# A change to a kernel

A Trainium2 kernel in Tile. Each change is traced through the code before it is run; then its result is given, and at the end why.

## The inputs

From the reference program:

~~~python
D_MODEL = 1024
BATCH = 1
SEQ = 1024
DEPTH = 2
DEC_BATCH = 8
DEC_SEQ = 1
PAST_LEN = 1024
PAGE_SIZE = 128
N_EVEN = (DEPTH + 1) // 2
N_ODD = DEPTH // 2
EPS = 1e-6
CONV_K = 4
ATT_HEADS = 8
ATT_HD = 64
ATT_W = ATT_HEADS * ATT_HD
ROT_DIM = ATT_HD // 4
ROPE_THETA = 500000.0
DILATION_PATTERNS = ((128, 1), (512, 4), (2048, 16))
WIN_MAX = max(w for w, _ in DILATION_PATTERNS)
SSD_HEADDIM = 64
SSD_INNER = D_MODEL
SSD_HEADS = SSD_INNER // SSD_HEADDIM
SSD_GROUPS = 2
SSD_STATE = 128
SSD_CHUNK = 128
SSD_CONV_CH = SSD_INNER + 2 * SSD_GROUPS * SSD_STATE
EVEN_SPLITS = (ATT_W, ATT_W, ATT_W, ATT_W, SSD_INNER, SSD_CONV_CH, SSD_HEADS)
EVEN_IN = sum(EVEN_SPLITS)
EVEN_MIX = ATT_W + SSD_INNER
MLSTM_INNER = 2 * D_MODEL
MLSTM_HEADS = 8
MLSTM_HD = MLSTM_INNER // MLSTM_HEADS
MLSTM_CHUNK = 128
ODD_SPLITS = (MLSTM_INNER, MLSTM_INNER, MLSTM_INNER, MLSTM_INNER, MLSTM_HEADS, MLSTM_HEADS, MLSTM_INNER)
ODD_IN = sum(ODD_SPLITS)
~~~

The reference program's inputs, by name, type and shape:

~~~text
x_prompt: float32 [1, 1024, 1024]
x_sample: float32 [8, 1, 1024]
cache_attn_k: float32 [1, 8, 1024, 8, 64]
cache_attn_v: float32 [1, 8, 1024, 8, 64]
state_ssd_conv: float32 [1, 8, 3, 1536]
state_ssd: float32 [1, 8, 16, 64, 128]
state_mlstm_conv: float32 [1, 8, 3, 4096]
state_mlstm_c: float32 [1, 8, 8, 256, 256]
state_mlstm_n: float32 [1, 8, 8, 256]
state_mlstm_m: float32 [1, 8, 8]
norm_w: float32 [2, 1024]
final_norm_w: float32 [1024]
w_in_even: float32 [1, 1024, 4624]
w_out_even: float32 [1, 1536, 1024]
ssd_conv_w: float32 [1, 4, 1536]
ssd_conv_b: float32 [1, 1536]
ssd_dt_bias: float32 [1, 16]
ssd_a_log: float32 [1, 16]
ssd_d: float32 [1, 16]
ssd_norm_w: float32 [1, 1024]
w_in_odd: float32 [1, 1024, 10256]
w_out_odd: float32 [1, 2048, 1024]
mlstm_conv_w: float32 [1, 4, 4096]
mlstm_conv_b: float32 [1, 4096]
mlstm_igate_b: float32 [1, 8]
mlstm_fgate_b: float32 [1, 8]
mlstm_norm_w: float32 [1, 2048]
~~~

## The kernel

This version passes the check below. Parts that the changes do not touch are left out, as marked.

~~~python
from collections import deque
from contextlib import ExitStack
import concourse.bass as bass
from concourse import mybir
F32 = mybir.dt.float32
F32R = mybir.dt.float32r
AF = mybir.ActivationFunctionType
ALU = mybir.AluOpType
AX = mybir.AxisListType
PSUM = bass.MemoryType.PSUM
DRAM = bass.MemoryType.DRAM
T = 1032
NP = 1024
NS = 8
CH = 344
W1 = 388
VC = 258
KB = 3
SLABS0 = 15
SLABS1 = 15
PS_MM = 3
EPS = 1e-6
PIECES = ((0, 128), (128, 128), (256, 256), (512, 520))
LOG1P = [1.0, 1.0 / 3, 1.0 / 5, 1.0 / 7, 1.0 / 9, 1.0 / 11, 1.0 / 13, 1.0 / 15]
def body(ctx, tc, I, O):
    nc = tc.nc
    V, A, G, PE = nc.vector, nc.scalar, nc.gpsimd, nc.tensor
    mult, add, sub, mx, mn = ALU.mult, ALU.add, ALU.subtract, ALU.max, ALU.min
    load = nc.sync.dma_start
    store = nc.sync.dma_start
    def pool(name, bufs=1, stack=ctx, **kw):
        return stack.enter_context(tc.tile_pool(name=name, bufs=bufs, **kw))
    gcst = pool("gcst")
    smg = pool("smg", 2)
    xpool = pool("xpool", 16)
    rawp = pool("rawp", 3)
    tmpp = pool("tmpp", 4)
    ps = pool("ps", 4, space=PSUM)
    dr = pool("dr", 1, space=DRAM)
    cur = {}
    def scope(tag, slabs):
        st = ctx.enter_context(ExitStack())
        cur["stack"] = st
        cur["cst"] = pool("cst" + tag, 1, st)
        cur["sm"] = pool("sm" + tag, 2, st)
        cur["slab"] = pool("slab" + tag, slabs, st)
        return st
    def S(name, dt=F32):
        return cur["slab"].tile([128, 1040], dt, tag="S", name=name)
    def XS(name, dt=F32R):
        return xpool.tile([128, 1040], dt, tag="X", name=name)
    def EP(name, dt=F32):
        return cur["ep"].tile([128, 1040], dt, tag="E", name=name)
    def SM(name, shape, bufs=2, dt=F32):
        return cur["sm"].tile(shape, dt, tag=name, name=name, bufs=bufs)
    def R(name, shape, bufs=2):
        return SM(name, shape, bufs, F32R)
    def MM(name="mm"):
        return ps.tile([128, 512], F32, tag="mm", name=name, bufs=PS_MM)
    def X(name="ax"):
        return ps.tile([128, 512], F32, tag="ax", name=name, bufs=8 - PS_MM)
    def TMP(name="tmp"):
        return tmpp.tile([128, 520], F32, tag="tmp", name=name)
    def D(name, shape):
        return dr.tile(shape, F32, name=name)
    def C(name, shape, src=None, p=None):
        t = (p or cur["cst"]).tile(shape, F32, name=name)
        if src is not None:
            load(t, src)
        return t
    def split(hi, lo, src, eng=V):
        A.copy(hi, src)
        eng.tensor_tensor(lo, src, hi.bitcast(F32), sub)
    def wsplit(src, n, th, tl, eng=V):
        raw = rawp.tile([128, 1040], F32, tag="raw", name="raw")
        load(raw[:, :n], src)
        split(th[:, :n], tl[:, :n], raw[:, :n], eng)
        return th, tl
    def mm3(out, terms):
        n = 3 * len(terms)
        i = 0
        for ah, al, bh, bl in terms:
            for l, r in ((ah, bh), (ah, bl), (al, bh)):
                PE.matmul(out, l, r, start=i == 0, stop=i == n - 1)
                i += 1
    class Weights:
        def __init__(self, srcs, engs=(V,), first=()):
            self.engs = deque(engs)
            self.first = deque(first)
            self.srcs = deque(srcs)
            self.ready = deque()
        def fetch(self):
            if self.srcs:
                src, n = self.srcs.popleft()
                p = cur["w"]
                th = p.tile([128, 1024], F32R, tag="wh", name="wh")
                tl = p.tile([128, 1024], F32R, tag="wl", name="wl")
                eng = self.first.popleft() if self.first else self.engs[0]
                self.ready.append(wsplit(src, n, th, tl, eng))
                self.engs.rotate(-1)
        def next(self, ahead=1):
            while len(self.ready) <= ahead and self.srcs:
                self.fetch()
            return self.ready.popleft()
    def proj_c(w, xh, xl, c):
        p = MM("pf")
        cs = slice(c * CH, (c + 1) * CH)
        terms = []
        for k in range(8):
            ws = slice(k * 128, (k + 1) * 128)
            terms.append((w[0][:, ws], w[1][:, ws], xh[k][:, cs], xl[k][:, cs]))
        mm3(p[:, :CH], terms)
        return p
    layer0 = scope("0", SLABS0)
    xs0 = []
    def x_load(c0, n):
        kk = 1024 // min(n, 512)
        tiles = [S(f"x{c0}").rearrange("p (j t) -> p j t", j=kk)[:, :, :n] if n == 520 else S(f"x{c0}")[:, : kk * n].rearrange("p (j t) -> p j t", j=kk) for _ in range(8 // kk)]
        for j, t in enumerate(tiles):
            load(t, I["xT"][:, j * kk : j * kk + kk, c0 : c0 + n])
        xs0.append(lambda k: tiles[k // kk][:, k % kk])
    x_load(*PIECES[0])
    ident = C("ident", [128, 128], I["ident"], gcst)
    normw = C("normw", [128, 2, 8], I["normw"], gcst)
    ones = C("ones", [128, 128], None, gcst)
    G.memset(ones, 1.0)
    mhalf = C("mhalf", [128, 16], None, gcst)
    G.memset(mhalf, -0.5)
    def blocks(n):
        w = 65 if n == 260 else 128
        return w, [(o, min(w, n - o)) for o in range(0, n, w)]
    def stat_r(accs, n, scale, post):
        p = X("pst")
        r = smg.tile([128, 8], F32, tag="str", name="str")
        w, bl = blocks(n)
        for j, (o, m) in enumerate(bl):
            for i, acc in enumerate(accs):
                PE.matmul(p[:m, j : j + 1], acc[:, o : o + m], ones[:, 0:1], start=i == 0, stop=i == len(accs) - 1)
        nb = n // w
        for m, js in ((w, slice(0, nb)), (n % w, slice(nb, nb + 1))):
            if m:
                rs = r[:m, js]
                V.tensor_scalar(rs, p[:m, js], scale, EPS, mult, add)
                G.tensor_tensor(rs, rs, mhalf[:m, js], ALU.pow)
                if post != 1.0:
                    V.tensor_scalar(rs, rs, post, None, mult)
        return r
    def r_bcast(r, n):
        out = []
        for j, (o, m) in enumerate(blocks(n)[1]):
            if o % 512 == 0:
                p = X("prb")
                out.append((o, min(512, n - o), p))
            dg = smg.tile([128, 128], F32, tag="dg", name="dg")
            V.tensor_scalar(dg[:m, :m], ident[:m, :m], r[:m, j : j + 1], None, mult)
            PE.matmul(p[:, o % 512 : o % 512 + m], ones[:m, :], dg[:m, :m], start=True, stop=True)
        return out
    def hsum(acc, src, first, dve=False):
        q = acc if first else TMP("sq")[:, : src.shape[-1]]
        if dve:
            V.tensor_tensor(q, src, src, mult)
        else:
            A.activation(q, src, AF.Square)
        if not first:
            V.tensor_tensor(acc, acc, q, add)
    def scaled(t, src, wcol, pbs):
        for o, w, p in pbs:
            V.scalar_tensor_tensor(t[:, o : o + w], src[:, o : o + w], wcol, p[:, :w], mult, mult)
    def sink(src, wcol, pbs, hi, lo, eng=V, xs=None):
        scaled(src, src, wcol, pbs)
        split(hi, lo, src, eng)
        if xs is not None:
            split(xs[:, 0:8], xs[:, 8:16], src[:, 512:520])
    def pairs(tiles):
        return lambda k, c0, w: tiles[k // 2][:, (k % 2) * 520 + c0 : (k % 2) * 520 + c0 + w]
    def gate_c(w, xh, xl, c, dst):
        p = proj_c(w, xh, xl, c)
        th = TMP("gth")
        A.activation(th[:, :CH], p[:, :CH], AF.Tanh, scale=0.5)
        V.scalar_tensor_tensor(dst, th[:, :CH], 1.0, p[:, :CH], add, mult)
    def conv_c(w, xh, xl, c, raw, samp):
        p = proj_c(w, xh, xl, c)
        if c < 2:
            A.copy(raw[:, 3 + c * CH : 3 + (c + 1) * CH], p[:, :CH])
        else:
            A.copy(raw[:, 3 + 2 * CH : 3 + NP], p[:, : CH - 8])
            V.tensor_copy(samp, p[:, CH - 8 : CH])
    def conv_tail(raw, o, w4, b1, tail):
        V.tensor_scalar(o[:, :NP], raw[:, 0:NP], w4[:, 0:1], b1, mult, add)
        for j in range(1, 4):
            V.scalar_tensor_tensor(o[:, :NP], raw[:, j : j + NP], w4[:, j : j + 1], o[:, :NP], mult, add)
        G.tensor_scalar(tail, raw[:, NP : NP + 3], 1.0, None, mult)
        A.activation(raw[:, :NP], o[:, :NP], AF.Tanh)
        V.scalar_tensor_tensor(o[:, :NP], raw[:, :NP], 1.0, o[:, :NP], add, mult)
    def conv_raw(raw=None):
        raw = S("craw") if raw is None else raw
        G.memset(raw[:, 0:3], 0.0)
        return raw
    def conv_sample(raws, hist, w, b, n, outconv):
        y = SM("csy", [128, n, 8], 1)
        t = SM("cst", [128, n, 8], 1)
        def wb(j):
            return w[:, :, j : j + 1].broadcast_to([128, n, 8])
        V.tensor_tensor(y, hist[:, :, 0, :], wb(0), mult)
        for j in range(1, 4):
            src = hist[:, :, j, :] if j < 3 else raws
            V.tensor_tensor(t, src, wb(j), mult)
            V.tensor_tensor(y, y, t, add)
        V.tensor_tensor(y, y, b.unsqueeze(2).broadcast_to([128, n, 8]), add)
        A.activation(t, y, AF.Tanh)
        V.scalar_tensor_tensor(t, t, 1.0, y, add, mult)
        store(outconv[:, :, 0:2, :], hist[:, :, 1:3, :])
        store(outconv[:, :, 2, :], raws)
        return t
    def softplus_neg(x, n, neg):
        sp = TMP("sp")
        a, e, u = (sp[:, j * 144 : j * 144 + n] for j in range(3))
        A.activation(e, x, AF.Abs)
        A.activation(e, e, AF.Exp, scale=-1.0)
        V.tensor_scalar(a, e, 2.0, None, add)
        V.reciprocal(a, a)
        V.tensor_tensor(e, e, a, mult)
        V.tensor_tensor(u, e, e, mult)
        V.tensor_scalar(a, u, LOG1P[7], None, mult)
        for c in LOG1P[6:0:-1]:
            V.scalar_tensor_tensor(a, a, c, u, add, mult)
        V.scalar_tensor_tensor(a, a, LOG1P[0], e, add, mult)
        if neg:
            V.tensor_scalar(x, x, 0.0, None, mn)
            V.scalar_tensor_tensor(x, a, -2.0, x, mult, add)
        else:
            V.tensor_scalar(x, x, 0.0, None, mx)
            V.scalar_tensor_tensor(x, a, 2.0, x, mult, add)
    xh = [XS(f"xh{k}") for k in range(8)]
    xl = [XS(f"xl{k}") for k in range(8)]
    w1stack = ctx.enter_context(ExitStack())
    w1p = pool("w1p", 5, w1stack)
    def w1_fetch(g, j):
        th = w1p.tile([128, 2 * W1], F32R, tag="w1h", name="w1h")
        tl = w1p.tile([128, 2 * W1], F32R, tag="w1l", name="w1l")
        return wsplit(I["w1"][g, j], 2 * W1, th, tl, (V, G)[j % 2])
    w1q = deque((g, j) for g in range(4) for j in range(4))
    w1r = deque()
    bg = deque()
    def bpump(n):
        for _ in range(n):
            if bg:
                bg.popleft()()
    def xn0_piece(i, c0, n):
        cs = slice(c0, c0 + n)
        box = {}
        def square(k):
            x = xs0[i](k)
            if i == 0:
                if k < 2:
                    box.setdefault("acc", []).append(TMP("acc")[:, :n])
                hsum(box["acc"][k % 2], x, k < 2, k % 2 == 1)
                return
            if k == 0:
                box["acc"] = [TMP("acc")[:, :n]]
            hsum(box["acc"][0], x, k == 0)
        def stat():
            box["r"] = stat_r(box["acc"], n, 1.0 / 1024, 1.0)
        def bcast():
            box["p"] = r_bcast(box["r"], n)
        def out(k):
            sink(xs0[i](k), normw[:, 0, k : k + 1], box["p"], xh[k][:, cs], xl[k][:, cs], (V, G)[k % 2])
        bg.extend(lambda k=k: square(k) for k in range(8))
        bg.extend([stat, bcast])
        bg.extend(lambda k=k: out(k) for k in range(8))
    for i, (c0, n) in enumerate(PIECES):
        xn0_piece(i, c0, n)
    bpump(8)
    for _ in range(2):
        w1r.append(w1_fetch(*w1q.popleft()))
    x_load(*PIECES[1])
    for _ in range(2):
        w1r.append(w1_fetch(*w1q.popleft()))
    for p in PIECES[2:]:
        x_load(*p)
    bpump(10)
    blkT = C("blkT", [16, 128], I["blkT"], gcst)
    tri = C("tri", [128, 128], I["tri"], gcst)
    fnw = C("fnw", [128, 8], I["fnw"], gcst)
    rot_c = C("rot_c", [128, 9, 16], I["rot_c"])
    rot_s = C("rot_s", [128, 9, 16], I["rot_s"])
    amask = S("amask")
    load(amask[:, :512], I["amask"])
    dtr = C("dtr", [128, 9, 16])
    G.memset(dtr, 0.0)
    scw = C("scw", [128, 12, 4], I["scw"])
    scb = C("scb", [128, 12], I["scb"])
    G.tensor_scalar(scw, scw, 0.5, None, mult)
    G.tensor_scalar(scb, scb, 0.5, None, mult)
    dsk = C("dsk", [128, 8], I["dsk"])
    snw = C("snw", [128, 8], I["snw"])
    qd = D("qd", [8, 512])
    kd = D("kd", [8, 512])
    vd = D("vd", [8, 512])
    ad = D("ad", [4, 128, NP])
    zd = D("zd", [12, 128, T])
    qT = [None] * 4
    kT = [None] * 4
    vt = [None] * 4
    side = deque()
    def pump(n=1):
        for _ in range(n):
            if side:
                side.popleft()()
    att_state = {}
    vc = [None] * 4
    vcd = [D(f"vcd{g}", [1024, 128]) for g in range(4)]
    def att_load(g):
        vv = vt[g][:, :1024].rearrange("p (b f) -> p b f", b=8)
        store(vcd[g].rearrange("(b p) f -> p b f", p=128), vv)
        store(O["av"].rearrange("(b p) f -> p b f", p=128)[:, :, g * 128 : g * 128 + 128], vv)
        vc[g] = S("vc")
        load(vc[g][:, :1024].rearrange("p (b q) -> p b q", b=2), vcd[g].rearrange("(b p r) f -> p b (r f)", b=2, r=4))
    def att_block(b, j):
        if j < 4:
            i = 4 * b + j
            n = 128 if i == 0 else 256
            return slice(128 * i, 128 * i + 128), slice(128 * i + 128 - n, 128 * i + 128), n, amask[:, 256 - n : 256]
        r = j - 4
        n = 128 * (b + 1)
        return slice(512 * b + r, 512 * b + 512, 4), slice(r, 512 * (b + 1), 4), n, amask[:, 512 - n : 512]
    def att_a(u, g, b, j):
        if j == 0:
            u["s"] = SM("ast", [128, 2, 4, 2, 2])
            u["P"] = []
        if j % 4 == 0:
            u["P"].append([S("P"), S("P")])
        qs, ks, n, mask = att_block(b, j)
        kind, x = divmod(j, 4)
        pp = []
        for h in range(2):
            hs = slice(h * 64, h * 64 + 64)
            p = X("pS")
            PE.matmul(p[:, :n], qT[g][hs, qs], kT[g][hs, ks], start=True, stop=True)
            pp.append(p)
        for h in range(2):
            P = u["P"][kind][h][:, x * 256 : x * 256 + n]
            st = u["s"][:, kind, x, h]
            V.tensor_tensor_reduce(P, pp[h][:, :n], mask, scale=1.0, scalar=1e30, op0=add, op1=mn, accum_out=st[:, 0:1])
            A.activation(P, P, AF.Exp, bias=st[:, 0:1], scale=-1.0, accum_out=st[:, 1:2])
    def att_x(u, g, b):
        own = u["s"]
        oth = u["o"] = SM("aot", [128, 2, 4, 2, 2])
        dst = D(f"sx{g}{b}", [2, 512, 4])
        store(dst[0].rearrange("(i p) v -> p i v", p=128), own[:, 0].rearrange("p i h v -> p i (h v)"))
        store(dst[1].rearrange("(p r) v -> p r v", r=4), own[:, 1].rearrange("p i h v -> p i (h v)"))
        load(oth[:, 0].rearrange("p i h v -> p i (h v)"), dst[1].rearrange("(i p) v -> p i v", p=128))
        load(oth[:, 1].rearrange("p i h v -> p i (h v)"), dst[0].rearrange("(p r) v -> p r v", r=4))
    def att_f(u, g, b):
        own, oth = (t.rearrange("p k i h v -> p (k i h) v") for t in (u["s"], u["o"]))
        t = SM("aft", [128, 4, 16])
        V.tensor_tensor(t[:, 2], own[:, :, 0], oth[:, :, 0], mn)
        V.tensor_tensor(t[:, 0], t[:, 2], own[:, :, 0], sub)
        V.tensor_tensor(t[:, 1], t[:, 2], oth[:, :, 0], sub)
        A.activation(t[:, 0:2], t[:, 0:2], AF.Exp)
        V.tensor_tensor(t[:, 2], t[:, 0], own[:, :, 1], mult)
        V.tensor_tensor(t[:, 3], t[:, 1], oth[:, :, 1], mult)
        V.tensor_tensor(t[:, 2], t[:, 2], t[:, 3], add)
        V.reciprocal(t[:, 2], t[:, 2])
        V.tensor_tensor(t[:, 0], t[:, 0], t[:, 2], mult)
        u["f"] = t[:, 0].rearrange("p (k i h) -> p k i h", k=2, h=2)
    def att_b(u, g, b, j):
        kind, x = divmod(j, 4)
        _, _, n, _ = att_block(b, j)
        if j == 0:
            u["po"] = X("pO")
        po = u["po"]
        pt = X("pT")
        for h in range(2):
            P = u["P"][kind][h][:, x * 256 : x * 256 + n]
            V.tensor_scalar(P, P, u["f"][:, kind, x, h : h + 1], None, mult)
            for k in range(0, n, 128):
                PE.transpose(pt[:, h * n + k : h * n + k + 128], P[:, k : k + 128], ident)
        PT = TMP("PT")
        if j % 2:
            A.copy(PT[:, : 2 * n], pt[:, : 2 * n])
        else:
            V.tensor_copy(PT[:, : 2 * n], pt[:, : 2 * n])
        nk = n // 128
        for k in range(nk):
            for h in range(2):
                if kind == 0:
                    o = (4 * b + x + 1 - nk + k) * 128
                    v = vt[g][:, o + h * 64 : o + h * 64 + 64]
                    qs = slice(x * 128, x * 128 + 128)
                else:
                    o = (k * 4 + x) * 128
                    v = vc[g][:, o + h * 64 : o + h * 64 + 64]
                    qs = slice(x, 512, 4)
                PE.matmul(po[h * 64 : h * 64 + 64, qs], v, PT[:, h * n + k * 128 : h * n + k * 128 + 128], start=j + k == 0, stop=j == 7 and k == nk - 1)
        if j == 7:
            t = TMP("at")
            A.copy(t[:, :512], po)
            store(ad[g][:, 512 * b : 512 * b + 512], t[:, :512])
    attq = deque()
    units = []
    for g in range(4):
        for b in range(2):
            u = {}
            prev = units[-1] if units else None
            ag = [lambda u=u, g=g, b=b, j=j: att_a(u, g, b, j) for j in range(8)]
            ag.append(lambda u=u, g=g, b=b: att_x(u, g, b))
            bq = prev[1] if prev else []
            bq_self = [lambda u=u, g=g, b=b: att_f(u, g, b)] + [lambda u=u, g=g, b=b, j=j: att_b(u, g, b, j) for j in range(8)]
            units.append((u, bq_self))
            seq = ag[:4] + bq[:5]
            for i in range(5):
                seq += ag[4 + i : 5 + i] + bq[5 + i : 6 + i]
            attq.append((g, seq))
    attq = deque((g, f) for g, seq in attq for f in seq)
    attq.extend((3, f) for f in units[-1][1])
    def att_pump(n, limit):
        for _ in range(n):
            if attq and attq[0][0] < limit:
                attq.popleft()[1]()
    def qkv_block(g, b, wp):
        m = 128 if b < 8 else 8
        c0 = b * 128
        p = MM("pq")
        terms = []
        for k in range(8):
            wv = slice((k % 2) * W1, (k % 2) * W1 + W1)
            terms.append((xh[k][:, c0 : c0 + m], xl[k][:, c0 : c0 + m], wp[k // 2][0][:, wv], wp[k // 2][1][:, wv]))
        mm3(p[:m, :W1], terms)
        qk = SM("qk", [128, 4, 64], 3)
        A.copy(qk[:m].rearrange("p a b -> p (a b)"), p[:m, 0:256])
        V.tensor_copy(dtr[:m, b, 4 * g : 4 * g + 4], p[:m, 384:388])
        ra = SM("ra", [128, 4, 16])
        cb = rot_c[:m, b : b + 1, :].broadcast_to([m, 4, 16])
        s1 = rot_s[:m, b : b + 1, 0:8].broadcast_to([m, 4, 8])
        s2 = rot_s[:m, b : b + 1, 8:16].broadcast_to([m, 4, 8])
        G.tensor_tensor(ra[:m, :, 0:8], qk[:m, :, 8:16], s1, mult)
        G.tensor_tensor(ra[:m, :, 8:16], qk[:m, :, 0:8], s2, mult)
        G.tensor_tensor(qk[:m, :, 0:16], qk[:m, :, 0:16], cb, mult)
        G.tensor_tensor(qk[:m, :, 0:16], qk[:m, :, 0:16], ra[:m], add)
        if b < 8:
            V.tensor_copy(vt[g][:, c0 : c0 + 128], p[:, 256:384])
            store(O["ak"][c0 : c0 + 128, g * 128 : g * 128 + 128], qk[:, 2:4, :].rearrange("p a b -> p (a b)"))
            return qk
        gs = slice(g * 128, g * 128 + 128)
        vs = SM("vs", [8, 128])
        A.copy(vs, p[:8, 256:384])
        store(O["aks"][:, gs], qk[:8, 2:4, :].rearrange("p a b -> p (a b)"))
        store(O["avs"][:, gs], vs)
        store(qd[:, gs], qk[:8, 0:2, :].rearrange("p a b -> p (a b)"))
        store(kd[:, gs], qk[:8, 2:4, :].rearrange("p a b -> p (a b)"))
        store(vd[:, gs], vs)
    def qk_T(g, b, qk):
        c0 = b * 128
        pt = X("pqk")
        for j in range(2):
            PE.transpose(pt[:, j * 128 : j * 128 + 128], qk[:, 2 * j : 2 * j + 2, :].rearrange("p a b -> p (a b)"), ident)
        A.activation(qT[g][:, c0 : c0 + 128], pt[:, 0:128], AF.Copy, scale=-0.125)
        V.tensor_copy(kT[g][:, c0 : c0 + 128], pt[:, 128:256])
    for g in range(4):
        while len(w1r) < 4:
            w1r.append(w1_fetch(*w1q.popleft()))
        wp = [w1r.popleft() for _ in range(4)]
        qT[g], kT[g], vt[g] = S("qT"), S("kT"), S("vt")
        prev = None
        for b in range(9):
            qk = qkv_block(g, b, wp)
            if prev is not None:
                qk_T(g, b - 1, prev)
            prev = qk
            if b == 7 and w1q:
                w1r.append(w1_fetch(*w1q.popleft()))
            att_pump(4, g)
            if g == 0 and b < 4:
                bpump((18, 18, 9, 9)[b])
        att_load(g)
    w1stack.close()
    wstack0 = ctx.enter_context(ExitStack())
    cur["w"] = pool("wp0", 2, wstack0)
    cur["ep"] = pool("ep0", 3, wstack0)
    eap = pool("eap", 2, wstack0)
    wq0 = Weights([(I["wf"][f], 1024) for f in range(24)])
    dtb = C("dtb", [128, 16], I["dtb"].partition_broadcast(128))
    alog = C("alog", [128, 16], I["alog"].partition_broadcast(128))
    dtf = dtr.rearrange("p a b -> p (a b)")
    dta = C("dta", [128, 9, 16])
    dtaf = dta.rearrange("p a b -> p (a b)")
    acum = C("acum", [128, 128])
    nacum = C("nacum", [128, 128])
    wl = C("wl", [128, 128])
    dec = C("dec", [128, 128])
    acd = D("acd", [128, 128])
    def dt_prep():
        V.tensor_tensor(dtr, dtr, dtb.unsqueeze(1).broadcast_to([128, 9, 16]), add)
        softplus_neg(dtf, 144, False)
        A.activation(alog, alog, AF.Exp)
        V.tensor_scalar(alog, alog, -1.0, None, mult)
        V.tensor_tensor(dta, dtr, alog.unsqueeze(1).broadcast_to([128, 9, 16]), mult)
        pac = X("pac")
        PE.matmul(pac[:, 0:128], tri, dtaf[:, 0:128], start=True, stop=True)
        PE.matmul(pac[:, 128:256], ones, dtaf[:, 0:128], start=True, stop=True)
        PE.matmul(pac[:, 256:384], dtaf[:, 0:128], tri, start=True, stop=True)
        V.tensor_copy(acum, pac[:, 0:128])
        V.tensor_scalar(nacum, acum, -1.0, None, mult)
        V.tensor_tensor(wl, pac[:, 128:256], acum, sub)
        A.activation(wl, wl, AF.Exp)
        V.tensor_tensor(wl, wl, dtf[:, 0:128], mult)
        A.activation(dec, pac[:, 128:256], AF.Exp)
        act_sb = smg.tile([128, 128], F32, tag="dg", name="act_sb")
        V.tensor_copy(act_sb, pac[:, 256:384])
        store(acd, act_sb)
    decm = C("decm", [128, 129], I["decm"])
    q_b = C("q_b", [128, 64])
    k_b = C("k_b", [128, 64])
    v_b = C("v_b", [128, 64])
    dsc = C("dsc", [128, 129])
    dao = C("dao", [128, 66])
    attd = D("attd", [8, 512])
    asamp = C("asamp", [128, 4, 8])
    def dec_prep():
        for t, src in ((q_b, qd), (k_b, kd), (v_b, vd)):
            for hf in range(2):
                load(t[hf * 64 : hf * 64 + 64], src.rearrange("b (h d) -> (b h) d", d=64))
    def dec_k(j):
        t = EP("dk")
        load(t[:, :1024], I["ck"][:, j * 1024 : j * 1024 + 1024])
        tv = t[:, :1024].rearrange("p (a b) -> p a b", b=64)
        G.tensor_tensor(tv, tv, q_b.unsqueeze(1).broadcast_to([128, 16, 64]), mult)
        V.reduce_sum(dsc[:, j * 16 : j * 16 + 16], tv, AX.X)
    def dec_soft():
        t = SM("dnk", [128, 64], 1)
        V.tensor_tensor(t, q_b, k_b, mult)
        V.reduce_sum(dsc[:, 128:129], t, AX.X)
        V.scalar_tensor_tensor(dsc, dsc, 0.125, decm, mult, add)
        V.reduce_max(dao[:, 65:66], dsc, AX.X)
        nm_ = SM("dnm", [128, 1], 1)
        V.tensor_scalar(nm_, dao[:, 65:66], -1.0, None, mult)
        A.activation(dsc, dsc, AF.Exp, bias=nm_, accum_out=dao[:, 64:65])
    def dec_v(j):
        t = EP("dv")
        load(t[:, :1024], I["cv"][:, j * 1024 : j * 1024 + 1024])
        tv = t[:, :1024].rearrange("p (a b) -> p a b", b=128)
        G.tensor_tensor(tv, tv, dsc[:, 0:128].unsqueeze(1).broadcast_to([128, 8, 128]), mult)
        V.reduce_sum(dao[:, j * 8 : j * 8 + 8], tv, AX.X)
    def dec_fin():
        V.scalar_tensor_tensor(dao[:, 0:64], v_b, dsc[:, 128:129], dao[:, 0:64], mult, add)
        o2 = SM("do2", [64, 66], 1)
        load(o2, dao[64:128])
        e = SM("de", [64, 4], 1)
        V.tensor_tensor(e[:, 0:1], dao[0:64, 65:66], o2[:, 65:66], mx)
        V.tensor_tensor(e[:, 1:2], dao[0:64, 65:66], e[:, 0:1], sub)
        V.tensor_tensor(e[:, 2:3], o2[:, 65:66], e[:, 0:1], sub)
        A.activation(e[:, 1:3], e[:, 1:3], AF.Exp)
        V.tensor_scalar(o2[:, 0:65], o2[:, 0:65], e[:, 2:3], None, mult)
        V.scalar_tensor_tensor(o2[:, 0:65], dao[0:64, 0:65], e[:, 1:2], o2[:, 0:65], mult, add)
        V.reciprocal(e[:, 3:4], o2[:, 64:65])
        V.tensor_scalar(o2[:, 0:64], o2[:, 0:64], e[:, 3:4], None, mult)
        store(attd.rearrange("b (h d) -> (b h) d", d=64), o2[:, 0:64])
        o3 = TMP("do3")[:8, :512]
        load(o3, attd)
        att_state["o3"] = o3
    def dec_fin2():
        o3 = att_state["o3"]
        p = X("pda")
        for g in range(4):
            PE.transpose(p[:, g * 8 : g * 8 + 8], o3[:, g * 128 : g * 128 + 128], ident[:8, :8])
        V.tensor_copy(asamp.rearrange("p a b -> p (a b)"), p[:, 0:32])
    dq = deque([dec_prep])
    dq.extend(lambda j=j: dec_k(j) for j in range(8))
    dq.append(dec_soft)
    dq.extend(lambda j=j: dec_v(j) for j in range(8))
    dq.append(dec_fin)
    def rest():
        pass
    def dpump(n):
        for _ in range(n):
            if dq:
                dq.popleft()()
    scs = C("scs", [128, 12, 3, 8], I["scs"])
    xbs = C("xbs", [128, 12, 8])
    cvo = C("cvo", [128, 12, 3])
    xbc = []
    for f in range(12):
        w = wq0.next()
        raw = conv_raw()
        o = S("cout")
        for c in range(3):
            conv_c(w, xh, xl, c, raw, xbs[:, f])
            if f < 6:
                att_pump(2, 4)
            if f > 3:
                dpump(1)
        conv_tail(raw, o, scw[:, f], scb[:, f : f + 1], cvo[:, f])
        xbc.append(o)
        if f == 5:
            att_pump(80, 4)
        if f == 7:
            dt_prep()
    xy, bc = xbc[:8], xbc[8:]
    store(O["sconv"], cvo)
    st = C("ssdst", [128, 1040])
    ssd_state = {}
    def ssd_prep(c, g):
        tok = slice(c * 128, c * 128 + 128)
        g0 = c * 16 + g * 8
        E = EP("sE")[:, :1024]
        load(E, acd[g0 : g0 + 8, :].rearrange("h i -> (h i)").partition_broadcast(128))
        Ev = E.rearrange("p (h i) -> p h i", h=8)
        Bt, Ct = bc[g], bc[2 + g]
        ea = None
        if c > 0:
            ea = eap.tile([128, 512], F32, tag="ea", name="ea")
            for u in range(2):
                src = acd[g0 : g0 + 8, :].rearrange("(j u) i -> u j i", u=2)[u]
                load(ea[u * 64 : u * 64 + 64].rearrange("p (j i) -> p j i", j=4), src.partition_broadcast(64))
        G.affine_select(Ev, Ev, [[0, 8], [1, 128]], ALU.is_ge, -1e30, base=0, channel_multiplier=-1)
        for h in range(8):
            A.activation(Ev[:, h], Ev[:, h], AF.Exp, bias=nacum[:, g0 + h : g0 + h + 1])
        if c > 0:
            A.activation(ea, ea, AF.Exp)
        pc = X("pcb")
        PE.matmul(pc[:, 0:128], Bt[:, tok], Ct[:, tok], start=True, stop=True)
        PE.transpose(pc[:, 128:256], Bt[:, tok], ident)
        V.tensor_tensor(Ev, Ev, pc[:, 0:128].unsqueeze(1).broadcast_to([128, 8, 128]), mult)
        bt = SM("sbt", [128, 128])
        A.copy(bt, pc[:, 128:256])
        px = X("pxt")
        for j in range(4):
            PE.transpose(px[:, j * 128 : j * 128 + 128], xy[4 * g + j][:, tok], ident)
        xx = S("sx")
        gi = slice(g0, g0 + 8)
        xd = xx[:, 0:512].rearrange("p (h d) -> p h d", h=8)
        xw = xx[:, 512:1024].rearrange("p (h d) -> p h d", h=8)
        pxv = px.rearrange("p (h d) -> p h d", h=8)
        V.tensor_tensor(xd, pxv, dtf[:, gi].unsqueeze(2).broadcast_to([128, 8, 64]), mult)
        V.tensor_tensor(xw, pxv, wl[:, gi].unsqueeze(2).broadcast_to([128, 8, 64]), mult)
        ssd_state[c, g] = (Ev, ea, bt, xx, xd)
    def ssd_main(c, g):
        tok = slice(c * 128, c * 128 + 128)
        gi = slice(c * 16 + g * 8, c * 16 + g * 8 + 8)
        Ev, ea, bt, xx, xd = ssd_state.pop((c, g))
        py = X("py")
        for j in range(4):
            for hh in range(2):
                h = 2 * j + hh
                o = py[hh * 64 : hh * 64 + 64, j * 128 : j * 128 + 128]
                PE.matmul(o, xd[:, h], Ev[:, h], start=True, stop=True)
        if c > 0:
            pi = X("pi")
            for j in range(4):
                PE.matmul(pi[:, j * 128 : j * 128 + 128], st[:, g * 512 + j * 128 : g * 512 + j * 128 + 128], bc[2 + g][:, tok], start=True, stop=True)
        pl = X("psl")
        PE.matmul(pl, bt, xx[:, 512:1024], start=True, stop=True)
        sg = st[:, g * 512 : g * 512 + 512]
        if c > 0:
            V.tensor_tensor(ea, pi, ea, mult)
        if c == 0:
            V.tensor_copy(sg, pl)
        else:
            sv = sg.rearrange("p (h d) -> p h d", h=8)
            V.tensor_tensor(sv, sv, dec[:, gi].unsqueeze(2).broadcast_to([128, 8, 64]), mult)
            V.tensor_tensor(sg, sg, pl, add)
        for j in range(4):
            f = 4 * g + j
            V.scalar_tensor_tensor(xy[f][:, tok], xy[f][:, tok], dsk[:, f : f + 1], py[:, j * 128 : j * 128 + 128], mult, add)
            if c > 0:
                G.tensor_tensor(xy[f][:, tok], xy[f][:, tok], ea[:, j * 128 : j * 128 + 128], add)
    x_b = C("x_b", [128, 64])
    y_b = C("y_b", [128, 64])
    BC_b = C("BC_b", [128, 256])
    B_b, C_b = BC_b[:, 0:128], BC_b[:, 128:256]
    dsc2 = C("dsc2", [128, 4])
    sxd = D("sxd", [64, 128])
    sdd = D("sdd", [8, 32])
    syd = D("syd", [8, 1024])
    def dss_prep():
# ... lines 677 to 684 left out
        t2 = smg.tile([128, 128], F32, tag="dg", name="dst2")[:64]
# ... lines 686 to 700 left out
    def dss_step(j):
# ... lines 702 to 705 left out
        for u in range(2):
            o = TMP("dso")[:, :512]
            ov = o.rearrange("p (a b) -> p a b", b=128)
            tu = t[:, u * 512 : u * 512 + 512]
# ... lines 710 to 715 left out
    def dss_fin():
        V.scalar_tensor_tensor(y_b, x_b, dsc2[:, 2:3], y_b, mult, add)
        store(syd.rearrange("b (h d) -> (b h) d", d=64), y_b)
    def dss_load():
        o3 = rawp.tile([128, 1040], F32, tag="raw", name="so3")[:8, :1024]
        load(o3, syd)
        att_state["o3"] = o3
    def dss_fin2():
        o3 = att_state["o3"]
        p = X("psy")
        for f in range(8):
            PE.transpose(p[:, f * 8 : f * 8 + 8], o3[:, f * 128 : f * 128 + 128], ident[:8, :8])
        for f in range(8):
            V.tensor_copy(xy[f][:, NP:T], p[:, f * 8 : f * 8 + 8])
# ... lines 730 to 735 left out
    def mix_y(hv, alloc):
        n = 520 if hv else 512
        c0 = 512 * hv
        box = {}
        zs = deque()
        def zload(f):
            z = TMP("zl") if hv else eap.tile([128, 512], F32, tag="ea", name="zl")
            load(z[:, :n], zd[f, :, c0 : c0 + n])
            zs.append(z)
        def gate(f):
            y = xy[f][:, c0 : c0 + n]
            if f == 0:
                zload(0)
            if f < 7:
                zload(f + 1)
            V.tensor_tensor(y, y, zs.popleft()[:, :n], mult)
            if f == 0:
                box["acc"] = SM("yac", [128, 520], 1)[:, :n]
            hsum(box["acc"], y, f == 0)
        def stat():
            box["r"] = stat_r([box["acc"]], n, 0.25 / 1024, 0.5)
        def bcast():
            box["p"] = r_bcast(box["r"], n)
        def out(k):
            if k % 2 == 0:
                for u in range(2):
                    yop[hv][u].append(alloc(k // 2, u))
            hi, lo = (pairs(yop[hv][u])(k, 0, n) for u in range(2))
            sink(xy[k][:, c0 : c0 + n], snw[:, k : k + 1], box["p"], hi, lo)
        bg.extend(lambda f=f: gate(f) for f in range(8))
        bg.extend([rest, rest, stat, rest, bcast])
        bg.extend(lambda k=k: out(k) for k in range(8))
    def mix_att(hv, src, ps_):
        n = 520 if hv else 512
        for p in ps_:
            for u in range(2):
                aop[hv][u].append(XS("ao"))
            r, hi, lo = (t.rearrange("p (j t) -> p j t", j=2)[:, :, :n] for t in (src(p), aop[hv][0][p], aop[hv][1][p]))
            split(hi, lo, r)
    def out_f(wq, nk, ops, hv, res, dst, done=None):
        n = 520 if hv else 512
        r = TMP("res")
        load(r[:, :n], res)
        if dst is None:
            dst = r
        pieces = ((0, 264, MM("po")), (264, 256, X("po"))) if hv else ((0, 512, MM("po")),)
        def mms(i, wt, piece):
            c0, m, p = piece
            w, o = wt
            ah, al = (ops[hv][u](i, c0, m) for u in range(2))
            ws = slice(o, o + 128)
            for q, (wt, at) in enumerate(((w[0], ah), (w[0], al), (w[1], ah))):
                PE.matmul(p[:, :m], wt[:, ws], at, start=i == 0 and q == 0, stop=i == nk - 1 and q == 2)
        def evac(piece):
            c0, m, p = piece
            V.tensor_tensor(dst[:, c0 : c0 + m], p[:, :m], r[:, c0 : c0 + m], add)
# ... lines 792 to 813 left out
    def wstream(wts):
        st_ = {"n": 0}
        def get(i):
            if st_["n"] % 8 == 0:
                st_["w"] = wts.next()
            o = (st_["n"] % 8) * 128
            st_["n"] += 1
            return st_["w"], o
        return get
    sq = deque((c, g) for c in range(8) for g in range(2))
    pend = deque()
    def ssd_pump(n=1):
        for _ in range(n):
            if sq:
                k = sq.popleft()
                ssd_prep(*k)
                pend.append(k)
            if len(pend) > 1 or (pend and not sq):
                ssd_main(*pend.popleft())
# ... lines 833 to 835 left out
    for f in range(12):
# ... lines 837 to 847 left out
        for c in range(3):
            t = TMP("gz")
            c0 = c * CH
            if f >= 8:
                a = TMP("al")
                n = min(CH, NP - c0)
                load(a[:, :n], ad[f - 8, :, c0 : c0 + n])
# ... lines 855 to 872 left out
            if c > 0:
                n = max(512 - c0, 0)
                V.scalar_tensor_tensor(t[:, n:CH], t[:, n:CH], 0.5, a[:, n:CH], mult, mult)
                store(zd[f][:, c0 + n : c0 + CH], t[:, n:CH])
            bpump(2)
    bpump(40)
    mix_att(0, lambda p: gA[p], (0, 1))
    def operand(hv, u):
        def f(i, c0, w):
            if i < 8:
                return pairs(yop[hv][u])(i, c0, w)
            return pairs(aop[hv][u])(i - 8, c0, w)
        return f
    xsm = gcst.tile([128, 8, 16], F32R, name="xsm")
    hacc = st
    xh1, xl1 = [], []
    def xn1_piece(hv, src):
        n = 520 if hv else 512
        c0 = 512 * hv
        box = {}
        def stat():
            box["r"] = stat_r([hacc[:, hv * 520 : hv * 520 + n]], n, 1.0 / 1024, 1.0)
        def bcast():
            box["p"] = r_bcast(box["r"], n)
        def out(k):
            if hv == 0:
                xh1.append(XS(f"yh{k}"))
                xl1.append(XS(f"yl{k}"))
            hi, lo = (t[k][:, c0 : c0 + n] for t in (xh1, xl1))
            sink(src(k)[:, :n], normw[:, 1, k : k + 1], box["p"], hi, lo, G if hv and k % 4 < 3 else V, xsm[:, k] if hv else None)
        bg.extend([stat, bcast])
        bg.extend(lambda k=k: out(k) for k in range(8))
    def h1_reload(k):
        t = eap.tile([128, 512], F32, tag="ea", name="h1r")
        load(t, h1d[k][:, 0:512])
        return t
    def attB(p):
        r = rawp.tile([128, 1040], F32, tag="raw", name="atB")
        load(r.rearrange("p (j t) -> p j t", j=2), zd[8 + 2 * p : 10 + 2 * p, :, 512:T].rearrange("j p t -> p j t"))
        return r
# ... lines 913 to 915 left out
    for hv in range(2):
# ... lines 917 to 920 left out
        for f in range(8):
# ... lines 922 to 925 left out
            if hv == 0:
                if f == 0:
                    mix_y(1, lambda k, u: S("mh", F32R))
                if f < 7:
                    bpump(4)
                if f in (4, 6):
                    mix_att(1, attB, (f // 2 - 2,))
            elif f == 1:
                xn1_piece(0, h1_reload)
            if hv and f > 1:
                bpump(2)
    xn1_piece(1, lambda k: pairs(h1)(k, 0, 520))
    bpump(40)
    xh, xl = xh1, xl1
    wstack0.close()
# ... lines 941 to 944 left out
    gb = C("gb", [128, 16], I["gb"].partition_broadcast(128))
    wgr = TMP("wgr")[:, :128].rearrange("p (a b) -> p a b", b=16)
    load(wgr, I["wg"])
    wgs = cur["cst"].tile([128, 8, 32], F32R, name="wgs")
# ... lines 949 to 976 left out
    def gates_c(c):
        p = MM("pg")
        cs = slice(c * CH, (c + 1) * CH)
        for k in range(8):
            PE.matmul(p[:32, :CH], wgs[:, k], xh[k][:, cs], start=k == 0, stop=False)
            PE.matmul(p[:32, :CH], wgs[:, k], xl[k][:, cs], start=False, stop=k == 7)
        A.copy(g32[:32, cs], p[:32, :CH])
    def gates():
# ... lines 985 to 1006 left out
        PE.transpose(pa[:64, 0:128], av, ident)
        gp = [TMP("gp")[:64, :128] for j in range(2)]
        V.tensor_copy(gp[0], pa[:64, 0:128])
        for j in range(7):
# ... lines 1011 to 1027 left out
        V.tensor_scalar(gmax, gmax, mpc, None, mx)
        nmu = TMP("nmu")[:64, :128]
        V.tensor_scalar(nmu, gmax, -1.0, None, mult)
        store(mud[0], nmu)
# ... lines 1032 to 1055 left out
    def head_norm(x, d, m, half):
        V.reciprocal(d[:, 1:2], d[:, 0:1])
        if half != 1.0:
            V.tensor_scalar(d[:, 1:2], d[:, 1:2], half, None, mult)
        bs = SM("mbs", [128, 8], 3)[:m]
        V.bn_stats(bs[:, 0:6], x)
        V.bn_aggr(bs[:, 6:8], bs[:, 0:6])
        V.tensor_scalar(d[:, 2:3], bs[:, 7:8], d[:, 1:2], d[:, 1:2], mult, mult)
        G.tensor_scalar(d[:, 2:3], d[:, 2:3], EPS, None, add)
        G.tensor_tensor(d[:, 2:3], d[:, 2:3], mhalf[:m, 0:1], ALU.pow)
        G.tensor_tensor(d[:, 2:3], d[:, 2:3], d[:, 1:2], mult)
        V.tensor_scalar(x, x, bs[:, 6:7], d[:, 2:3], sub, mult)
    def ml_prep(hd, c):
# ... lines 1069 to 1071 left out
        E = SM("mE", [128, 128], 3)
# ... lines 1073 to 1130 left out
    def ml_out(hd, c):
        h = hd["h"]
        tok = slice(c * 128, c * 128 + 128)
        x = hd["x", c]
        pH = X("mH")
        for j in range(2):
            PE.transpose(pH[:, j * 128 : j * 128 + 128], x[:, j * 128 : j * 128 + 128], ident)
        hT = SM("mhT", [128, 2, 128])
        for j in range(2):
            V.scalar_tensor_tensor(hT[:, j], pH[:, j * 128 : j * 128 + 128], mnw[:, 2 * h + j : 2 * h + j + 1], hd["z"][j][:, tok], mult, mult)
        store(hTd[2 * h : 2 * h + 2, :, tok].rearrange("j p t -> p j t"), hT)
    def dml_group(g):
        v32 = SM("v32", [16, 264], 1)
        o32 = SM("o32", [16, 256], 1)
        v2 = TMP("v2")[:16, :512].rearrange("p (j e) -> p j e", j=2)
        for j, t in ((0, v32), (1, o32)):
            load(t[:, 0:256], svo[0, j, g].rearrange("b h e -> (b h) e"))
# ... lines 1148 to 1192 left out
        def fin():
            pr = X("pdr")
            PE.matmul(pr[:16, 0:258], blk, num[:, 0:258], start=True, stop=True)
            d = SM("dd32", [16, 6], 1)
            V.tensor_copy(d[:, 4:6], pr[:16, 256:258])
            V.tensor_scalar(d[:, 0:1], d[:, 4:5], -1.0, d[:, 5:6], mult, mx)
            V.tensor_tensor(d[:, 0:1], d[:, 0:1], d[:, 4:5], mx)
            A.activation(o32, o32, AF.Tanh, scale=0.5)
            V.scalar_tensor_tensor(o32, o32, 1.0, pr[:16, 0:256], add, mult)
            head_norm(o32, d, 16, 0.5)
        def fin2():
            ph = X("pdh")
            for j in range(2):
                PE.transpose(ph[:, j * 16 : j * 16 + 16], o32[:, j * 128 : j * 128 + 128], ident[:16, :16])
            for h2 in range(2):
                for j in range(2):
                    t_ = 2 * (2 * g + h2) + j
                    pv = ph[:, j * 16 : j * 16 + 16].rearrange("p (b h) -> p h b", h=2)[:, h2]
                    V.scalar_tensor_tensor(hss[:, t_], pv, mnw[:, t_ : t_ + 1], szs[:, t_], mult, mult)
# ... lines 1212 to 1215 left out
    def wv_fetch(n):
        for _ in range(n):
            h, j = wvp.popleft()
            wvr.append(wsplit(I["wvo"][h, j], 1024, S("wvh", F32R), S("wvl", F32R), G))
    def vo_block(hd, c, wv):
# ... lines 1221 to 1235 left out
        else:
            for k in range(8):
                o = (k % 2) * 512
                for u in range(2):
                    PE.matmul(p[:16], xsm[:, k], wv[k // 2][u][:, o : o + 512], start=k == 0 and u == 0, stop=k == 7 and u == 1)
            vo8 = TMP("vo8")[:, :512]
            A.copy(vo8[:16], p[:16])
            for u in range(2):
                for j in range(2):
                    store(svo[u, j, g, :, h2], vo8[u * 8 : u * 8 + 8, j * 256 : j * 256 + 256])
    def mstage(hd, c):
        if c < 8:
            ml_prep(hd, c)
        if 1 <= c <= 8:
            ml_main(hd, c - 1)
        if 2 <= c <= 9:
            ml_out(hd, c - 2)
    def head_end(hd):
        h = hd["h"]
        for j in range(2):
            store(O["mc"][h, j * 128 : j * 128 + 128], hd["C"][:, j, 0:256])
        V.tensor_scalar(nout[:, 2 * h : 2 * h + 2], hd["C"][:, :, 256], 0.5, None, mult)
    tail = deque()
    for h in range(8):
# ... lines 1260 to 1262 left out
        for jj in range(2):
            if h == 0 and jj == 0:
                wts = [wq1.next(1), wq1.next(0)]
                raws = [conv_raw(rawp.tile([128, 1040], F32, tag="raw", name="craw")) for _ in range(2)]
# ... lines 1267 to 1307 left out
        for c in range(9):
            vo_block(hd, c, wv)
            if c == 1:
                p = X("pms")
                PE.transpose(p[:32, 0:128], t.rearrange("p a b -> p (a b)"), ident)
                t2 = TMP("mst2")[:32, :128]
                V.tensor_copy(t2, p[:32, 0:128])
                for j in range(4):
                    store(sqk[j // 2, g, :, h2, (j % 2) * 128 : (j % 2) * 128 + 128], t2[j * 8 : j * 8 + 8])
            mstage(hd, c)
        tail.append(lambda hd=hd: mstage(hd, 9))
        tail.append(lambda hd=hd: head_end(hd))
# ... lines 1320 to 1323 left out
    def hT_load(hv, ks):
        for k in ks:
            r = S("hld") if hv else rawp.tile([128, 1040], F32, tag="raw", name="hld")
            rv = r.rearrange("p (j t) -> p j t", j=2)
            load(rv[:, :, :512], hTd[2 * k : 2 * k + 2, :, 512 * hv : 512 * hv + 512].rearrange("j p t -> p j t"))
            hld.append(rv)
# ... lines 1330 to 1352 left out
    yacc = S("yacc")
    box = {}
    def fin_norm(hv, o, n, sq=[]):
        c0 = 512 * hv + o
        y2 = box[hv]
        bx = {}
        def stat():
            bx["r"] = stat_r([yacc[:, hv * 520 + o : hv * 520 + o + n]] + sq, n, 1.0 / 1024, 1.0)
        def bcast():
            bx["p"] = r_bcast(bx["r"], n)
        def one(k):
            if k % 2 == 0:
                bx["t"] = S("fin")
            t = bx["t"].rearrange("p (j t) -> p j t", j=2)[:, :, :n]
            scaled(t[:, k % 2], pairs(y2)(k, o, n), fnw[:, k : k + 1], bx["p"])
            if k % 2:
                store(O["yT"][:, k - 1 : k + 1, c0 : c0 + n], t)
        return [stat, bcast] + [lambda k=k: one(k) for k in range(8)]
    def last(dst, o, n):
        sq = TMP("sq")[:, :n]
        A.activation(sq, dst[:, o : o + n], AF.Square)
        return fin_norm(1, o, n, [sq])
    ops = [[pairs(m) for m in mixA], [pairs(m) for m in mixB]]
    wst = wstream(wqf)
    for hv in range(2):
        n = 520 if hv else 512
        c0 = 512 * hv
        y2 = box[hv] = []
        for f in range(8):
            if f % 2 == 0:
                y2.append(S("y2"))
            dst = pairs(y2)(f, 0, n)
            if hv and f == 7:
                bpump(40)
                out_f(wst, 16, ops, hv, h1d[f][:, c0 : c0 + n], dst, last)
                continue
            out_f(wst, 16, ops, hv, h1d[f][:, c0 : c0 + n], dst)
            hsum(yacc[:, hv * 520 : hv * 520 + n], dst, f == 0)
            pump(2)
            bpump(2)
            if hv == 0 and f == 5:
                hT_load(1, range(3))
# ... lines 1395 to 1406 left out
def host_inputs(inp):
# ... lines 1408 to 1412 left out
    def cols(v, n):
        return c(v.reshape(n, 128).T)
# ... lines 1415 to 1425 left out
    def ftiles(w):
        k, n = w.shape
        return w.reshape(k // 128, 128, n // 128, 128).transpose(2, 1, 0, 3).reshape(n // 128, 128, k)
# ... lines 1429 to 1438 left out
    d["ddp"] = c(np.tile(dd, 8).reshape(128, 1))
# ... lines 1440 to 1449 left out
    def count(dist):
        return ((dist >= 0) & (dist <= 128)).astype(int) + ((dist >= 0) & (dist <= 512) & (dist % 4 == 0)) + ((dist >= 0) & (dist <= 2048) & (dist % 16 == 0))
    def lnc(dist):
        n = count(dist)
        return np.where(n > 0, np.log(np.maximum(n, 1)), -1e30).astype(f32)
# ... lines 1455 to 1497 left out
OUTS = {
# ... lines 1499 to 1545 left out
def kernel(**inputs):
# ... lines 1547 to 1553 left out
    for n, a in arrays.items():
        feed["in_" + n] = a
        I[n] = nc.dram_tensor("in_" + n, a.shape, F32, kind="ExternalInput").ap()
    for n, shape in OUTS.items():
        O[n] = nc.dram_tensor("out_" + n, shape, F32, kind="ExternalOutput").ap()
# ... lines 1559 to 1563 left out
~~~

## The check

Each version is built for the chip and then run in the instruction-level simulator with its race detector on. The run must end, and the outputs must be finite and agree with the reference within bounds. A version can fail by a data race, a semaphore race, a deadlock, NaN or inf, wrong values, a read of memory that it has not written, or a refusal by the build. The simulator fills memory that was never written with NaN and refuses most reads of bytes that still belong to an earlier tile. Tile gives a tile its slot at its first write; tiles of one tag take their slots in the order in which the code first writes them, while other ready work may be reordered; a deadlock over slots is found when the kernel is built. The race detector takes semaphore waits and drains, with what follows from them, as order. Queue order serves between TensorE's matmuls and transposes, except in the row-tile case below; on another engine it does not order a compute instruction's write after an earlier compute instruction's read, whatever the distance. It also counts as data races, when nothing orders them, two engines on one PSUM bank and 32-partition quadrant, reads included; two matmuls from different row tiles of one tiling mode into one bank and quadrant; and two Pool instructions in which different Q7 cores both read or both write the same 16 partitions, the cores being counted from each operand's start partition. A wait on an engine's compute instruction covers its earlier compute instructions. Most reads of SBUF or PSUM bytes last written under another tensor's name are refused, padding included.

## Change 1, to the kernel above

~~~diff
--- before.py
+++ after.py
@@ -472,7 +472,7 @@
                 w1r.append(w1_fetch(*w1q.popleft()))
             att_pump(4, g)
             if g == 0 and b < 4:
-                bpump((18, 18, 9, 9)[b])
+                bpump((18, 14, 11, 11)[b])
         att_load(g)
     w1stack.close()
     wstack0 = ctx.enter_context(ExitStack())
~~~

### Trace

1. There is one hunk, inside `for b in range(9)` at g=0. The tuple indexed by `bpump(...)` goes from (18, 18, 9, 9) to (18, 14, 11, 11). It moves closures of `bg` relative to `qkv_block`. Touched are, among others, the xh and xl tiles (tag "X"), the `prb` PSUM tile (tag "ax"), the `acc` and `sq` tiles (tag "tmp"), and the xs0 slabs. No shape, pool or index changes.

2. Contents of `bg`. `xn0_piece` queues 8 squares, `[stat, bcast]` and 8 outs, so 18 closures a piece. The four pieces (0,128), (128,128), (256,256), (512,520) make 72 closures. Before the loop, `bpump(8)` and `bpump(10)` take 18, which is all of piece 0. The loop took 18+18+9+9 = 54 and now takes 18+14+11+11 = 54. The total still empties the queue, so `bg` is empty before `mix_y` extends it.

3. Position inside an iteration. The order is `qk = qkv_block(g, b, wp)`, then `qk_T` of the previous block, `att_pump(4, g)`, and last `bpump`. Whatever block b reads must therefore have been written by the pumps up to iteration b-1.

4. Trip b=0. The block reads `xh[k][:, c0 : c0 + m]` with c0=0, m=128, which is piece 0, complete. The pump of 18 then writes piece 1, columns 128 to 255, for all k.

5. Trip b=1. The block reads columns 128:256 of every k, and piece 1 is complete. The pump is now 14: squares 0 to 7 (8), stat (9), bcast (10), out(0) to out(3) (14). Piece 2, columns 256 to 511, is now in xh[0..3] and xl[0..3] only. out(4) to out(7) stay queued.

6. Trip b=2. Is anything else writing xh[4..7], columns 256:384, before this block? `qkv_block(0, 2, wp)` has c0=256, m=128 and loops `for k in range(8)`, appending `xh[k][:, c0 : c0 + m], xl[k][:, c0 : c0 + m]` as the stationary operands for `mm3`. The only writer of these columns is `sink(xs0[i](k), ..., xh[k][:, cs], xl[k][:, cs], ...)` in out(k) with i=2, cs = 256:512. For k=4..7 those four closures run in `bpump(11)` after this block. The tiles already own slots through the piece 0 write, so the read is legal as an allocation, but these bytes have no writer yet.

7. Can the scheduler rescue this? Tile draws dependencies from the order in which instructions are traced. The matmul comes before out(4)'s write in that order, so the pair becomes a write after a read: the write waits for the matmul, never the reverse. The read therefore precedes the write on every schedule.

8. What do the bytes hold? `xpool` has 16 slots under tag "X", and xh and xl take 8+8 = 16 at first use, so no earlier X tile used these slots. The pools opened before it stay open on `ctx`, so nothing was released into the region. Columns 256 to 383 of xh[4] were never written by anything. That is a read of unwritten memory; its NaN fill would otherwise go through PSUM `pq` into qk, dtr and vt.

9. Trip b=3. The pump after b=2 took out(4..7) and squares 0 to 6 of piece 3, 11 in all. Block 3 reads columns 384:512, by then complete. The last pump takes square 7, stat, bcast and 8 outs, again 11, so piece 3 is complete before block 4 at c0=512.

10. Slots held across the new boundaries. Piece 2's `prb` is one 512-wide tile (n=256) held over block 2 and `qk_T(0, 1)`, which uses one "ax" tile for `pqk`. With 5 "ax" buffers there is room. Piece 3's `acc` is held in "tmp" from the b=2 pump to stat in b=3; between them only `sq` uses that tag, and block 3 takes no TMP. Four buffers suffice, so no slot cycle arises.

11. Ordering hazards. out(4..7) write xh and xl by ScalarE, and by VectorE or Pool, after the TensorE read. Tile places those waits, so this is no race.

12. Weighing. Slots, totals and waits all hold up, but block 2 reads xh[4..7] and xl[4..7], columns 256:384, before any writer, on every schedule. The forecast is that the simulator meets this as a read of never-written memory at the first matmul with k=4 in block 2 of g=0. NaN downstream is the same fault seen later.

Verdict before the run: it reads memory that it has not written, or goes out of bounds (chance of passing: 2 in 100).

### Result

The version read memory that it had not written, or went out of bounds.

~~~text
RuntimeError: Attempt to read data for sbuf tensor xh4_98 (id: 15) accessed memory that's uninitialized
~~~

## Trying a fix

Steps 5 and 6 found this fault: the message's `xh4` is the first of the tiles whose piece 2 columns await `out(4)` when block 2 reads them. The repair must run 36 closures by b=1; four move into b=0, keeping the change's 14.

~~~diff
--- before.py
+++ after.py
@@ -473,5 +473,5 @@
             att_pump(4, g)
             if g == 0 and b < 4:
-                bpump((18, 14, 11, 11)[b])
+                bpump((22, 14, 9, 9)[b])
         att_load(g)
     w1stack.close()
~~~

The pumps reach 22, 36, 45 and 54, so piece 2 is complete before block 2 and piece 3 before block 4. The new order puts squares 0 to 3 of piece 2 before block 1. One `acc` then stays in tag "tmp" over that block, which takes no TMP at g=0, and four buffers leave room for `sq`. The later two boundaries fall where they did in the passing kernel, so a second fault is unlikely. Chance of passing: 96 in 100.

The patched version passed the check.

The run confirms that 36 closures by b=1 remove the read and that the new boundaries build; the patched version was not run on a chip. The patch cures the fault by moving producers ahead of block 2. It keeps the change's 14 at b=1 but gives up both 11s and adds four closures to b=0. The tuple (22, 14, 11, 11) would fit too, since `bpump` skips an empty queue; it was not run.

## Why change 1 failed

The rule comes from the check: a plain matmul's read of memory never written is refused. Tile orders a later write behind an earlier read, so no wait can repair the order. In the kernel before the change, the second 18 finished all eight outs first.

A chip would be harmed (not run): the matmuls would use leftover SBUF bytes in the q, k, v and dt projections of group g=0 for tokens 256 to 383.

The trace in hindsight. The forecast was right, by the true cause. Step 6 decided it, and step 7 showed that tracing order fixes the read ahead of the write. The failing run bears out step 10's conclusion too: a deadlock over slots is found at the build, and this version got past the build to a refused read in the simulator. No deciding line was left out.

To carry over. When a change shifts counts in a tuple that drains a queue of producer closures between consumer blocks, an unchanged total proves nothing: count, before each block, whether every closure that writes the columns it reads has been taken, for all k.
